# A change to a kernel

A Trainium2 kernel in Tile. Each change is traced through the code before it is run; then its result is given, and at the end why.

## The inputs

From the reference program:

~~~python
D_MODEL = 1024
BATCH = 1
SEQ = 256
DEPTH = 2
D_MIX = D_MODEL
HEAD_DIM = 64
DIFF_HEADS = D_MIX // 256
DIFF_QK_DIM = HEAD_DIM
DIFF_V_DIM = 2 * HEAD_DIM
DSA_HEADS = D_MIX // 256
DSA_DIM = HEAD_DIM
IDX_HEADS = D_MIX // 128
IDX_DIM = HEAD_DIM
FOX_HEADS = D_MIX // 256
FOX_DIM = HEAD_DIM
DIFF_WIDTH = DIFF_HEADS * DIFF_V_DIM
DSA_WIDTH = DSA_HEADS * DSA_DIM
FOX_WIDTH = FOX_HEADS * FOX_DIM
DSA_TOPK_MAX = 256
Q_BLOCK = 128
ROPE_THETA = 10000.0
LN_EPS = 1e-5
SUBLN_EPS = 1e-5
NEG_INF = -1e30
DEEPNORM_ALPHA = (2 * DEPTH) ** 0.25
DEEPNORM_BETA = (8 * DEPTH) ** -0.25
IDX_WEIGHT_SCALE = (IDX_HEADS * IDX_DIM) ** -0.5
VALUE_COLS = ('diff_v', 'dsa_v', 'fox_v')
IN_WIDTH = sum(n for _, n in IN_SPLITS)
CTX_LEN = 256
GRID_W = 64
EPS = 1e-6
D_CONV = 512
CONV_WIDTH = 31
GLA_HEADS = 4
GLA_DK = 64
GLA_DV = 128
GLA_QK = GLA_HEADS * GLA_DK
GLA_V = GLA_HEADS * GLA_DV
GLA_RANK = 16
GLA_GATE_NORM = 16.0
GLA_CHUNK = 64
ATT_HEADS = 8
ATT_KV_HEADS = 2
ATT_HD = 64
def setup_inputs(seed=0):
    out = dict(first_inputs(seed))
    for name, value in second_inputs(seed + 1).items():
        if name != "x":
            out[name + "_2"] = value
    return out
def setup_inputs(seed=0):
    import zlib
    import numpy as np
    out = dict(_drawn_inputs(seed))
    spreads = {}
    factors = {'b_f': 64.0,
     'lam_q1': 4.398,
     'lam_k1': 4.757,
     'lam_q2': 5.287,
     'g_subln': 8.0,
     'norm_g_2': 8.0,
     'b_mod_2': 6.679,
     'b_in_2': 8.0,
     'conv_dw_b_2': 8.0,
     'conv_ln_g_2': 8.0,
     'conv_ln_b_2': 8.0,
     'gla_b_gate_2': 8.0,
     'gla_norm_g_2': 8.0,
     'q_norm_g_2': 8.0,
     'k_norm_g_2': 8.0}
    for name, (base, spread) in spreads.items():
        noise = np.random.default_rng([zlib.crc32(name.encode()), seed]).standard_normal(out[name].shape)
        drawn = base * np.exp(spread * noise) if base else spread * noise
        out[name] = jnp.asarray(drawn.astype(out[name].dtype))
    for name, factor in factors.items():
        out[name] = (out[name] * factor).astype(out[name].dtype)
    return out
~~~

## The kernel

This version passes the check below. Parts that the changes do not touch are left out, as marked.

~~~python
import math
from contextlib import ExitStack
import numpy as np
import concourse.bass as bass
import concourse.tile as tile
from concourse import mybir
from concourse._compat import with_exitstack
F32 = mybir.dt.float32
F32R = mybir.dt.float32r
BF = mybir.dt.bfloat16
I32 = mybir.dt.int32
AF = mybir.ActivationFunctionType
# ... lines 13 to 44 left out
def pack(w, units):
    parts = []
    for _, k0, kk, cols in units:
        blk = w.reshape(-1, 128, w.shape[1])[k0:k0 + kk]
        blk = np.concatenate([blk[:, :, a:a + n] for a, n in cols], axis=2)
        parts.append(np.ascontiguousarray(blk.transpose(1, 0, 2)).reshape(-1))
    return np.concatenate(parts)
def unit_table(prefix, units, base):
    t = []
    for key, _, kk, cols in units:
        n = ncols(cols)
        t.append((prefix + key, base, kk, n))
        base += 128 * kk * n
    return t, base
def bc(ap, shape):
    return ap.to_broadcast(shape)
# ... lines 61 to 76 left out
        t = g.sp.tile([128, kk * n], F32, name=f'wr_{key}', tag='wraw', bufs=g.RAW)
# ... lines 78 to 87 left out
        wh = g.sp.tile([128, kk * n], F32R, name=f'wh_{key}', tag='wh', bufs=g.WB)
# ... lines 89 to 127 left out
def split_out(g, hi, lo, src, scale=1.0, scalar_ap=None):
    nc = g.nc
    sc = scalar_ap if scalar_ap is not None else scale
    nc.scalar.activation(hi, src, AF.Copy if scalar_ap is None else AF.Identity, scale=sc)
    return nc.vector.scalar_tensor_tensor(lo, src, sc, hi.bitcast(F32), op0=OP.mult, op1=OP.subtract)
def softmax_rows(g, ps, nh, K, scale, name):
# ... lines 134 to 137 left out
    nc.vector.tensor_scalar(nb, mx, -scale, None, op0=OP.mult)
    return nb
def block1(g, l, xTh, xTl, xtok, W, last, extra=lambda c: None, pre_out=lambda: None, hold=None, each=lambda tb: None):
    nc, sp, pp = g.nc, g.sp, g.pp
    li = 0.8 - 0.6 * math.exp(-0.3 * l)
    P = lambda n: g.par(f'{n}{l}')
    idf, idb, msk = g.idf, g.idb, g.causal
    tbs = [slice(0, 128), slice(128, 256)]
    def gemm(key, n, post, nch=4, seq=False, fill=None):
        ps = [pp.tile([128, 512], F32, name=f'g{l}{key}{tb}', tag='gm', bufs=g.GM) for tb in range(2)]
        def part(tb, js):
            for j in js:
                wh, wl = W.get(f'{l}{key}{j}')
                nk = wh.shape[1]
                for kk in range(nk):
                    k = nk * j + kk
# ... lines 154 to 163 left out
    def rope(ps, c0, nh, dst, tb, name):
        src = ps[:, c0:c0 + 64 * nh].rearrange("p (h d) -> p h d", d=64)
        cos, sin = g.rope1[:, tb, 0, :], g.rope1[:, tb, 1, :]
        t = g.t2([128, 8, 64], name + 'rt')
        nc.vector.tensor_mul(t[:, :nh, 0:32], src[:, :, 32:64], sin[:, None, 0:32].to_broadcast([128, nh, 32]))
        nc.vector.tensor_mul(t[:, :nh, 32:64], src[:, :, 0:32], sin[:, None, 32:64].to_broadcast([128, nh, 32]))
        nc.vector.tensor_mul(dst, src, cos[:, None, :].to_broadcast([128, nh, 64]))
        nc.vector.tensor_add(dst, dst, t[:, :nh])
    def transp(src, n, dst, name, eng):
        ps = pp.tile([128, 4, 128], F32, name=name + 'tp', tag='at', bufs=g.AT)
        for i in range(n):
            nc.tensor.transpose(ps[:, i, :], src[:, i * 128:(i + 1) * 128], idf)
# ... lines 176 to 186 left out
    av = fvn[:, 768:896].rearrange("p (a b) -> p a b", a=2)
    selw = [fvn[:, 896 + 128 * i:1024 + 128 * i].bitcast(BF) for i in range(2)]
    ff = sp.tile([128, 2, 4], F32, name=f'ff{l}', tag='ff', bufs=1)
    def post_a(ps, tb):
        ra = g.t2([128, 8, 64], f'ra{l}{tb}')
        rope(ps, 0, 6, ra[:, 0:6], tb, f'a{l}{tb}')
        r2 = g.t2([128, 4, 64], f'rb{l}{tb}')
        nc.vector.tensor_copy(r2.rearrange("p (a b) d -> p a b d", a=2),
                              ra[:, 4:6, None, :].to_broadcast([128, 2, 2, 64]))
        nc.scalar.copy(av[:, tb, :], ps[:, 384:448])
        nc.vector.tensor_scalar(aw[:, tb, :], ps[:, 448:456], float(512 ** -0.5), None, op0=OP.mult)
        nc.vector.tensor_copy(ff[:, tb, :], ps[:, 456:460])
        pt = pp.tile([128, 4, 128], F32, name=f'at{l}{tb}', tag='at', bufs=g.AT)
        for i in range(2):
            nc.tensor.transpose(pt[:, i, :], ra[:, 2 * i:2 * i + 2, :].rearrange("p a d -> p (a d)"), idf)
        for i in range(2):
            nc.tensor.transpose(pt[:, 2 + i, :], r2[:, 2 * i:2 * i + 2, :].rearrange("p a d -> p (a d)"), idf)
        nc.scalar.copy(aT[:, :, tbs[tb]], pt)
    def post_rope(ps, tb, dst, nm):
        r = g.t2([128, 8, 64], f'{nm}{l}{tb}')
        rope(ps, 0, 8, r, tb, f'{nm}{l}{tb}')
        transp(r.rearrange("p h d -> p (h d)"), 4, dst[:, :, tbs[tb]], f'{nm}{l}{tb}', 'a')
    def idx_scores(tb):
        K = 128 * (tb + 1)
        acc = g.t2([128, 2, 256], f'ia{l}{tb}')
# ... lines 212 to 214 left out
        for hs in [range(p + o, p + o + 2 * hpb, 2) for o in range(0, 8, 2 * hpb) for p in range(2)]:
            ps = pp.tile([128, hpb, K], F32, name=f'is{l}{tb}{hs[0]}', tag='at', bufs=g.AT)
# ... lines 217 to 219 left out
            rl = g.t2([128, hpb, K], f'ir{l}{tb}{hs[0]}')
# ... lines 221 to 233 left out
        wk = g.t2([128, 2, 256], f'wk{l}{tb}')
# ... lines 235 to 245 left out
    def attend(tb, nh, score, v_of, width, name, out):
        K = 128 * (tb + 1)
        nk = tb + 1
        sums = sp.tile([128, nh], F32, name=name + 'su', tag='su', bufs=4)
        po = pp.tile([128, nh, width], F32, name=name + 'po', tag='at', bufs=g.AT)
        for hs in (range(0, nh, 2), range(1, nh, 2)):
            n, h0 = len(hs), hs[0]
            ps = pp.tile([128, n, K], F32, name=f'{name}s{h0}', tag='at', bufs=g.AT)
# ... lines 254 to 257 left out
            for j, h in enumerate(hs):
                nc.scalar.activation(e[:, j, :], ps[:, j, :], AF.Exp, bias=nb[:, j:j + 1], scale=0.125,
                                     accum_out=sums[:, h:h + 1])
            pT = pp.tile([128, n, nk, 128], F32, name=f'{name}t{h0}', tag='at', bufs=g.AT)
            for j in range(n):
                for b in range(nk):
                    nc.tensor.transpose(pT[:, j, b, :], e[:, j, tbs[b]], idf)
            eT = g.tq([128, n, nk, 128], f'{name}T{h0}')
            nc.scalar.copy(eT, pT)
            for j, h in enumerate(hs):
                for b in range(nk):
                    nc.tensor.matmul(po[:, h, :], eT[:, j, b, :], v_of(h, b), start=b == 0, stop=b == nk - 1)
        out(po, sums)
    def mask_causal(ps):
        nc.tensor.matmul(ps, idb, msk, start=False, stop=True)
    def dsa(tb, sel):
# ... lines 274 to 277 left out
        def out(po, sums):
            rc = sp.tile([128, 4], F32, name=f'drc{l}{tb}', tag='rc', bufs=4)
            nc.vector.reciprocal(rc, sums)
            nc.vector.tensor_mul(mixed[:, tb, 512:768].rearrange("p (h d) -> p h d", d=64), po,
                                 rc[:, :, None].to_broadcast([128, 4, 64]))
        attend(tb, 4, score, lambda h, b: av[:, b, :], 64, f'da{l}{tb}', out)
# ... lines 284 to 288 left out
    def scalars():
        lam = P('lam')
        ls = sp.tile([128, 2], F32, name=f'ls{l}', tag='ls', bufs=1)
        scr = g.t2([128, 64], f'lscr{l}')
# ... lines 293 to 303 left out
    def diff(tb, nlam):
        K, nk = 128 * (tb + 1), tb + 1
        po = pp.tile([128, 4, 128], F32, name=f'dfo{l}{tb}', tag='at', bufs=g.AT)
# ... lines 307 to 309 left out
        for h0 in range(0, 4, hpg):
            es, nbs = [], []
            for m in range(2):
                r = slice(64 * m, 64 * m + 64)
                ps = pp.tile([128, hpg, K], F32, name=f'df{l}{tb}{h0}{m}', tag='at', bufs=g.AT)
                for j in range(hpg):
                    for b in range(nk):
# ... lines 317 to 321 left out
                for j in range(hpg):
                    nc.scalar.activation(e[:, j, :], ps[:, j, :], AF.Exp, bias=nb[:, j:j + 1], scale=0.125,
                                         accum_out=sums[:, h0 + j, m:m + 1])
                es.append(e)
            hsl = slice(h0, h0 + hpg)
            nc.vector.reciprocal(rcs[:, hsl, :], sums[:, hsl, :])
            pT = pp.tile([128, hpg, nk, 128], F32, name=f'dft{l}{tb}{h0}', tag='at', bufs=g.AT)
            for j in range(hpg):
# ... lines 330 to 332 left out
                nc.vector.scalar_tensor_tensor(es[0][:, j, :], es[1][:, j, :], c, es[0][:, j, :], op0=OP.mult, op1=OP.add)
                for b in range(nk):
                    nc.tensor.transpose(pT[:, j, b, :], es[0][:, j, tbs[b]], idf)
            eT = g.tq([128, hpg, nk, 128], f'dfT{l}{tb}{h0}')
            nc.scalar.copy(eT, pT)
            for j in range(hpg):
                h = h0 + j
                for b in range(nk):
                    nc.tensor.matmul(po[:, h, :], eT[:, j, b, :], dv[:, b, 128 * h:128 * h + 128], start=b == 0,
                                     stop=b == nk - 1)
        ss = sp.tile([128, 4], F32, name=f'dss{l}{tb}', tag='dss', bufs=2)
        sq = g.t2([128, 128], f'dsq{l}{tb}')
        for h in range(4):
            nc.scalar.activation(sq, po[:, h, :], AF.Square, scale=rcs[:, h, 0:1], accum_out=ss[:, h:h + 1])
# ... lines 347 to 349 left out
        nc.vector.tensor_mul(mixed[:, tb, 0:512].rearrange("p (h d) -> p h d", d=128), po,
                             f[:, :, None].to_broadcast([128, 4, 128]))
    def fox_gates():
        z = sp.tile([128, 8], F32, name=f'fz{l}', tag='fz', bufs=1)
        zf = z.rearrange("p (t h) -> p t h", t=2)
        nc.vector.tensor_add(zf, ff, P('bf')[:, None, :].to_broadcast([128, 2, 4]))
# ... lines 356 to 361 left out
        nc.vector.reciprocal(s, s)
# ... lines 363 to 371 left out
        ps = pp.tile([4, 256], F32, name=f'fc{l}', tag='at', bufs=g.AT)
# ... lines 373 to 376 left out
    def fox(tb):
# ... lines 378 to 383 left out
        def out(po, sums):
            rc = sp.tile([128, 4], F32, name=f'frc{l}{tb}', tag='rc', bufs=4)
            nc.vector.reciprocal(rc, sums)
            nc.vector.tensor_mul(mixed[:, tb, 768:1024].rearrange("p (h d) -> p h d", d=64), po,
                                 rc[:, :, None].to_broadcast([128, 4, 64]))
# ... lines 389 to 400 left out
    def silu(c, ps, tb):
        tg = g.t2([128, 512], f'tg{l}{c}{tb}')
        nc.scalar.activation(tg, ps, AF.Tanh, scale=0.5)
        nc.vector.scalar_tensor_tensor(gates[:, tb, 512 * c:512 * c + 512], tg, 1.0, ps, op0=OP.add, op1=OP.mult)
    def gate(c, tb):
        sg = gates[:, tb, 512 * c:512 * c + 512]
        nc.vector.tensor_mul(sg, sg, mixed[:, tb, 512 * c:512 * c + 512])
        pt = pp.tile([128, 4, 128], F32, name=f'mt{l}{c}{tb}', tag='at', bufs=g.AT)
        for i in range(4):
            nc.tensor.transpose(pt[:, i, :], sg[:, 128 * i:128 * i + 128], idf)
        split_out(g, mTh[:, 4 * c:4 * c + 4, tbs[tb]], mTl[:, 4 * c:4 * c + 4, tbs[tb]], pt, 0.5, sc['g'] if c == 0 else None)
# ... lines 412 to 424 left out
        I=lambda: gemm('I', 512, lambda ps, tb: silu(1, ps, tb)),
# ... lines 426 to 454 left out
    def norm(tb):
        y = mixed[:, tb, :]
        nm = sp.tile([128, 1], F32, name=f'nm{l}{tb}', tag='nm', bufs=2)
        nc.vector.tensor_scalar(nm, s2[tb][:, 0:1], s2[tb][:, 1:2], -1.0 / 1024, op0=OP.add, op1=OP.mult)
        sq = g.t2([128, 1024], f'lsq{l}{tb}', BF)
# ... lines 460 to 462 left out
        for c in range(2):
            cs = slice(512 * c, 512 * c + 512)
            nc.vector.tensor_scalar(y[:, cs], y[:, cs], nm, r, op0=OP.add, op1=OP.mult)
            pt = pp.tile([128, 4, 128], F32, name=f'yt{l}{tb}{c}', tag='at', bufs=g.AT)
            for i in range(4):
                nc.tensor.transpose(pt[:, i, :], y[:, 512 * c + 128 * i:512 * c + 128 * i + 128], idf)
            ks = slice(4 * c, 4 * c + 4)
            if last:
                for i in range(4):
                    k = 4 * c + i
                    nc.scalar.activation(nxT[:, k, tbs[tb]], pt[:, i, :], AF.Identity, scale=lg[:, k:k + 1],
                                         bias=lb[:, k:k + 1])
            else:
                x32 = g.t2([128, 4, 128], f'x32{l}{tb}{c}')
                for i in range(4):
                    k = 4 * c + i
                    nc.vector.tensor_scalar(x32[:, i, :], pt[:, i, :], lg[:, k:k + 1], lb[:, k:k + 1],
# ... lines 480 to 511 left out
for _n, _w in (('val', 512), ('glu', 512), ('cg', 512), ('gq', 256), ('gk', 256), ('gv', 512), ('gg', 512), ('lf', 16),
               ('lb', 16), ('aq', 512), ('ak', 128), ('av', 128), ('ag', 512), ('m1', 1024), ('m2', 1024), ('m3', 1024)):
# ... lines 514 to 523 left out
def units_in2():
# ... lines 525 to 530 left out
    akv = [O2['ak'], (O2['lf'][0], 32), O2['av']]
# ... lines 532 to 555 left out
def mod_unit(g, l, W, c, whole=False):
    nc, sp, pp = g.nc, g.sp, g.pp
# ... lines 558 to 573 left out
    pt = pp.tile([128, 4, 2], F32, name=f'modt{l}{c}', tag='at', bufs=g.AT)
    for i in range(4):
        nc.tensor.matmul(pt[:, i, :], r[:, 128 * i:128 * i + 128], g.idf[0:2, 0:2] if whole else g.sel4, start=True, stop=True)
    nc.vector.tensor_add(g.mod[l][:, 4 * c:4 * c + 4, :], pt,
                         g.bmod[l][:, 4 * c:4 * c + 4, None].to_broadcast([128, 4, 2]))
    if c in (2, 3):
        k = slice(4 * (c - 2), 4 * (c - 2) + 4)
        nc.vector.scalar_tensor_tensor(g.modA[l][:, k], g.mod[l][:, 4 * c:4 * c + 4, :], 1.0,
                                       g.ng[l][:, k, None].to_broadcast([128, 4, 2]), op0=OP.add, op1=OP.mult)
def norm_prep(g, l, seqs, hT, a, n):
    nc, sp, pp = g.nc, g.sp, g.pp
    nm = f'np{l}{seqs[0][1]}{a}'
    nb, ns = n // 128, len(seqs)
    ss = pp.tile([128, ns * nb], F32, name=nm + 'ss', tag='at', bufs=g.AT)
    nk = 512 // n
    for j, (sT, w) in enumerate(seqs):
        pr = g.t2([128, 2, 256], f'{nm}pr{j}')
        for i in range(8 // nk):
            q = g.t2([128, nk, n], f'{nm}q{j}{i}')
            nc.scalar.activation(q, sT[:, nk * i:nk * i + nk, a:a + n], AF.Square)
            p = pr[:, i % 2, 0:n]
            if i < 2:
                nc.vector.tensor_add(p, q[:, 0], q[:, 1])
            else:
                nc.vector.tensor_add(q[:, 0], q[:, 0], q[:, 1])
                nc.vector.tensor_add(p, p, q[:, 0])
            if nk == 4:
                nc.vector.tensor_add(q[:, 2], q[:, 2], q[:, 3])
                nc.vector.tensor_add(p, p, q[:, 2])
        for b in range(nb):
            c = nb * j + b
            for i in range(2):
                nc.tensor.matmul(ss[:, c:c + 1], pr[:, i, 128 * b:128 * b + 128], g.ones[:, 0:1], start=i == 0, stop=i == 1)
    y = rsqrt(g, ss, ns * nb, 1.0 / 1024, 1e-6, nm)
    rb = pp.tile([128, ns * n], F32, name=nm + 'rb', tag='at', bufs=g.AT)
    for c in range(ns * nb):
        nc.tensor.matmul(rb[:, 128 * c:128 * c + 128], y[:, c:c + 1].to_broadcast([128, 128]), g.idf, start=True, stop=True)
    for j, (sT, w) in enumerate(seqs):
        ts = slice(256 * w + a, 256 * w + a + n)
        for k in range(0, 8, nk):
            x = g.t2([128, nk, n], f'{nm}x{j}{k}')
            for i in range(nk):
                sh = g.mod[l][:, k + i, w:w + 1]
                hh, hl = (t[(k + i) // 4][:, (k + i) % 4, ts] for t in hT)
                nc.vector.scalar_tensor_tensor(x[:, i], sT[:, k + i, a:a + n], g.modA[l][:, k + i, w:w + 1],
                                               rb[:, n * j:n * j + n], op0=OP.mult, op1=OP.mult)
                nc.scalar.activation(hh, x[:, i], AF.Identity, bias=sh)
                nc.vector.scalar_tensor_tensor(hl, x[:, i], sh, hh.bitcast(F32), op0=OP.add, op1=OP.subtract)
def new_hT(g, l):
    return [[g.k8([128, 4, 512], f'hT{s}{i}_{l}', F32R) for i in range(2)] for s in 'hl']
def block2(g, l, hT, res_of, W, out=None, fill=lambda i: None):
    nc, sp, pp = g.nc, g.sp, g.pp
    full = l == 0
    T0, NT = (0, 512) if full else (256, 256)
    TB = range(4) if full else range(2, 4)
    tks = slice(T0, 512)
    idf = g.idf
    b_all, hb = g.bin[l], g.hbin[l]
    blk = lambda n, i: slice(BLK[n] + i, BLK[n] + i + 1)
    t2 = lambda nm, w=512, dt=F32: g.t2([128, w], f'{nm}_{l}', dt)
    k8 = lambda nm, sh, dt=F32: g.k8(sh, f'{nm}_{l}', dt)
    tgt = lambda nm: sp.tile([128, NT], F32, name=f'{nm}_{l}', tag='tg', bufs=TG)
    hTh, hTl = hT
    def fm(key, ts=tks):
        wh, wl = W.get(f'{l}{key}')
        n = ts.stop - ts.start
        ps = pp.tile([128, 512], F32, name=f'f{l}{key}', tag='gm', bufs=g.GM)
        for k in range(8):
            mm3(nc, ps[:, :n], wh[:, k], wl[:, k], hTh[k // 4][:, k % 4, ts], hTl[k // 4][:, k % 4, ts], k == 0, k == 7)
        return ps[:, :n]
    def tm(key, nch, tbs, n, post, seq=False):
        ps = {tb: pp.tile([128, 512], F32, name=f't{l}{key}{tb}', tag='gm', bufs=g.GM) for tb in tbs}
        def part(tb, js):
            c = slice(128 * tb, 128 * tb + 128)
            for j in js:
                wh, wl = W.get(f'{l}{key}{j}')
                for kk in range(wh.shape[1]):
                    k = (3 if nch == 3 else 2) * j + kk
                    mm3(nc, ps[tb][:, :n], hTh[k // 4][:, k % 4, c], hTl[k // 4][:, k % 4, c], wh[:, kk], wl[:, kk],
                        k == 0, k == 7)
        h = 0 if seq else nch // 2
        for j in range(h):
            for tb in tbs:
                part(tb, [j])
        for tb in tbs:
            part(tb, range(h, nch))
            post(ps[tb][:, :n], tb)
    def row(nm, n, parts=128):
        t = sp.tile([parts, n], F32, name=f'{nm}_{l}', tag='row', bufs=g.ROW)
        g.after(nc.sync.dma_start(t, g.rowsrc[nm](l)), W.last)
# ... lines 664 to 671 stand in the diff
    nc.gpsimd.memset(lrT[32:33, :], 1.0)
    qtok = k8('qtok', [128, NT // 128, 512])
    rs = sp.tile([128, 4, 8], F32, name=f'rs{l}', tag='rs', bufs=1)
    def qk_sq(src, nh, ss, nm):
        sq = t2(nm + 'sq', 64 * nh)
        nc.scalar.activation(sq, src, AF.Square)
        nc.vector.tensor_reduce(ss, sq.rearrange("p (h d) -> p h d", d=64), axis=AX.X, op=OP.add)
    def rope2(x, nh, tb, which, nm):
        cos, sin = g.rope2[l][:, which, 0, tb], g.rope2[l][:, which, 1, tb]
        t = t2(nm + 'rt', 64 * nh)
        v5 = lambda a: a.rearrange("p (h a f d) -> p h a f d", a=2, f=2, d=16)
        s4 = sin.rearrange("p (a f d) -> p a f d", a=2, f=2)
        for f in range(2):
            nc.vector.tensor_mul(v5(t)[:, :, :, f, :], v5(x)[:, :, :, 1 - f, :],
                                 s4[:, None, :, f, :].to_broadcast([128, nh, 2, 16]))
        x3 = x.rearrange("p (h d) -> p h d", d=64)
        nc.vector.tensor_mul(x3, x3, cos[:, None, :].to_broadcast([128, nh, 64]))
        nc.vector.tensor_add(x, x, t)
    def gain(x, nh, which):
        x3 = x.rearrange("p (h d) -> p h d", d=64)
        nc.vector.tensor_mul(x3, x3, g.qkg[l][:, which, None, :].to_broadcast([128, nh, 64]))
    kss = sp.tile([128, 8], F32, name=f'kss{l}', tag='kss', bufs=1)
    kbs = []
    def post_k(ps, tb):
        kl = t2(f'kb{tb}', 160)
        nc.vector.tensor_add(kl, ps[:, 0:160], akvb[:, 0:160])
        nc.vector.tensor_add(av2[:, tb, :, 0:64], ps[:, 160:288].rearrange("p (a d) -> p a d", a=2),
                             akvb[:, 160:288].rearrange("p (a d) -> p a d", a=2))
        kb = kl[:, 0:128]
        pt = pp.tile([32, 128], F32, name=f'lrt{l}{tb}', tag='at', bufs=g.AT)
        nc.tensor.transpose(pt, kl[:, 128:160], idf)
        nc.scalar.copy(lrT[0:32, 128 * tb:128 * tb + 128], pt)
        qk_sq(kb, 2, kss[:, 2 * tb:2 * tb + 2], f'k{tb}')
        ksl = kss[:, 2 * tb:2 * tb + 2]
        ky = rsqrt(g, ksl, 2, 1.0 / 64, 1e-6, f'kn{l}{tb}')
        k3 = kb.rearrange("p (h d) -> p h d", d=64)
        nc.vector.tensor_mul(k3, k3, ky[:, :, None].to_broadcast([128, 2, 64]))
        if tb < 2:
            gain(kb, 2, 1)
        else:
            rope2(kb, 2, tb - 2, 1, f'k{tb}')
        kd = t2(f'kd{tb}', 256)
        nc.vector.tensor_copy(kd.rearrange("p (a b d) -> p a b d", a=2, b=2), k3[:, :, None, :].to_broadcast([128, 2, 2, 64]))
        pt = pp.tile([128, 2, 128], F32, name=f'akt{l}{tb}', tag='at', bufs=g.AT)
        for i in range(2):
            nc.tensor.transpose(pt[:, i, :], kd[:, 128 * i:128 * i + 128], idf)
        ts = slice(128 * tb, 128 * tb + 128)
        nc.scalar.copy(k12[:, 0, :, ts], pt)
        nc.scalar.copy(k12[0:64, 1, :, ts], pt[0:64])
        nc.vector.tensor_sub(k12[64:128, 0, :, ts], pt[64:128], k12[64:128, 0, :, ts].bitcast(F32))
    def post_q(ps, tb):
        qb = t2(f'qb{tb}')
        nc.vector.tensor_add(qb, ps, aqb)
        qsl = rs[:, tb, :]
        qk_sq(qb, 8, qsl, f'q{tb}')
        y = rsqrt(g, qsl, 8, 1.0 / 64, 1e-6, f'qn{l}{tb}')
        nc.vector.tensor_scalar(qsl, y, 0.125, None, op0=OP.mult)
        if tb < 2:
            gain(qb, 8, 0)
        else:
            rope2(qb, 8, tb - 2, 0, f'q{tb}')
        nc.vector.tensor_mul(qtok[:, tb - TB[0]].rearrange("p (h d) -> p h d", d=64), qb.rearrange("p (h d) -> p h d", d=64),
                             qsl[:, :, None].to_broadcast([128, 8, 64]))
    aoT = k8('aoT', [128, 4, NT])
    tm('AKV', 3, (0, 1), 288, post_k)
    fill(0)
    tm('AKV', 3, (2, 3), 288, post_k, seq=full)
    if full:
        tm('AQ', 4, (0, 1), 512, post_q)
    tm('AQ', 4, (2, 3), 512, post_q, seq=full)
    NS = NT // 256
    upad, ucv = [], []
    for i in range(4):
        pv = fm(f'Va{i}')
        pg = fm(f'Vb{i}')
        up = sp.tile([128, NS, 286], F32, name=f'up{l}{i}', tag='up', bufs=g.UP)
        upad.append(up)
        nc.gpsimd.memset(up[:, :, 0:15], 0.0)
        nc.gpsimd.memset(up[:, :, 271:286], 0.0)
        tg = tgt(f'vt{i}')
        nc.scalar.activation(tg, pg, AF.Tanh, scale=0.5, bias=hb[:, blk('glu', i)])
        nc.vector.tensor_scalar(tg, tg, 0.5, 0.5, op0=OP.mult, op1=OP.add)
        nc.vector.scalar_tensor_tensor(up[:, :, 15:271], pv.rearrange("p (s t) -> p s t", t=256),
                                       b_all[:, blk('val', i)], tg.rearrange("p (s t) -> p s t", t=256), op0=OP.add,
                                       op1=OP.mult)
    dw = g.dw[l]
    def conv_taps():
        for i in range(4):
            ucv.append(sp.tile([128, NT], F32, name=f'ucv{l}{i}', tag='up', bufs=g.UP))
            o = ucv[i].rearrange("p (s t) -> p s t", t=256)
            for j in range(31):
                src = upad[i][:, :, j:j + 256]
                if j == 0:
                    yield nc.vector.tensor_scalar(o, src, dw[:, i, 0:1], g.dwb[l][:, i:i + 1], op0=OP.mult, op1=OP.add)
                else:
                    yield nc.vector.scalar_tensor_tensor(o, src, dw[:, i, j:j + 1], o, op0=OP.mult, op1=OP.add)
    taps = conv_taps()
    def some_taps(n, anchor):
        for _ in range(n):
            t = next(taps, None)
            if t is not None:
                g.after(t, anchor)
    def scores(tb, kv):
        nm = f'at{l}{tb}{kv}'
        K = 256 if tb < 2 else 512
        q = qtok[:, tb - TB[0]].rearrange("p (h d) -> p h d", d=64)
        qd = g.t2([128, 4, 2, 64], nm + 'qd')
        nc.scalar.copy(qd, q[:, 4 * kv:4 * kv + 4, None, :].to_broadcast([128, 4, 2, 64]))
        pq = pp.tile([128, 4, 128], F32, name=nm + 'q', tag='at', bufs=g.AT)
        for h in range(4):
            nc.tensor.transpose(pq[:, h, :], qd[:, h].rearrange("p a d -> p (a d)"), idf)
        q1 = g.tq([128, 4, 128], nm + 'q1', F32R)
        q2 = g.tq([128, 4, 128], nm + 'q2', F32R)
        nc.scalar.copy(q1, pq)
        nc.vector.tensor_sub(q2[0:64], pq[0:64], q1[0:64].bitcast(F32))
        mx = sp.tile([128, 4], F32, name=nm + 'mx', tag='mx', bufs=6)
        yield q1, q2
        n = 512 // K
        for h in range(0, 4, n):
            ps = pp.tile([128, n, K], F32, name=f'{nm}s{h}', tag='at', bufs=g.AT)
            for j in range(n):
                nc.tensor.matmul(ps[:, j, :], q1[:, h + j, :], k12[:, 0, kv, 0:K], start=True, stop=False)
                nc.tensor.matmul(ps[:, j, :], q2[0:64, h + j, :], k12[0:64, 1, kv, 0:K], start=False, stop=True)
            nc.vector.tensor_reduce(mx[:, h:h + n], ps, axis=AX.X, op=OP.max)
            if h + n < 4:
                yield
        ms = sp.tile([128, 2, 4], F32R, name=nm + 'ms', tag='nb', bufs=6)
        nc.vector.tensor_scalar(ms[:, 0], mx, -1.0, None, op0=OP.mult)
        nc.vector.scalar_tensor_tensor(ms[:, 1], mx, -1.0, ms[:, 0].bitcast(F32), op0=OP.mult, op1=OP.subtract)
        pm = pp.tile([8, 128], F32, name=nm + 'mt', tag='at', bufs=g.AT)
        nc.tensor.transpose(pm, ms.bitcast(F32).rearrange("p a h -> p (a h)"), idf)
        some_taps(TAPS[l], nc.vector.tensor_mul(q2[64:72], pm[:, None, :].to_broadcast([8, 4, 128]),
                                                g.hm[0:8, :, None].to_broadcast([8, 4, 128])))
        yield
# ... lines 806 to 812 stand in the diff
            nc.tensor.matmul(pe, k12[:, 0, kv, bs], q1, start=True, stop=False)
# ... lines 814 to 827 stand in the diff
        nxt = scores(tb, kv)
        qs = next(nxt)
        for st in range(4):
            next(prev, None)
            next(nxt, None)
        prev = weigh(tb, kv, *qs)
    for _ in prev:
        pass
    qkT = k8('qkT', [128, 4, 512])
    for mb in range(2):
        ps = fm(f'GK{mb}', ts=slice(0, 512))
        nc.scalar.activation(qkT[:, 2 + mb, :], ps, AF.Identity, bias=b_all[:, blk('gk', mb)])
    for mb in range(2):
        ps = fm(f'GQ{mb}')
        nc.scalar.activation(qkT[:, mb, tks], ps, AF.Identity, scale=0.125, bias=g.bq8[l][:, mb:mb + 1])
    gv = k8('gv', [128, 4, 512])
    for t in ((0, 1), (2, 3)):
        tm('GV', 4, t, 512, lambda ps, tb: nc.vector.tensor_add(gv[:, tb, :], ps, gvb), seq=t[0] == 0)
    st2 = g.t2([128, 2, 2, 128], f'sts{l}')
    sts = [st2[:, d] for d in range(2)]
    def gla(part):
        need_o = full or part == 1
        tsl = slice(256 * part, 256 * part + 256)
        gw = k8(f'gw{part}', [128, 2048]) if part else gw0
        of = gw[:, 0:1024].rearrange("p (t h e) -> p t h e", t=2, h=4)
        la = [t2(f'la{part}{tb}') for tb in range(2)]
        me = [t2(f'me{part}{tb}') for tb in range(2)]
        for tb in range(2):
            z = pp.tile([128, 512], F32, name=f'z{l}{part}{tb}', tag='at', bufs=g.AT)
            c = 256 * part + 128 * tb
            nc.tensor.matmul(z, lrT[:, c:c + 128], wup, start=True, stop=True)
            nc.vector.tensor_scalar(la[tb], z, 0.0, None, op0=OP.min)
            nc.vector.scalar_tensor_tensor(me[tb], la[tb], 2.0, z, op0=OP.mult, op1=OP.subtract)
            ex = nc.scalar.activation(me[tb], me[tb], AF.Exp)
        for tb in range(2):
            ln = nc.scalar.activation(me[tb], me[tb], AF.Ln, bias=1.0)
            g.after(ln, ex)
            nc.vector.tensor_sub(la[tb], la[tb], me[tb])
        for d in range(2):
            nm = f'gl{l}{part}{d}'
            cum = pp.tile([128, 2, 256], F32, name=nm + 'cum', tag='at', bufs=g.AT)
            for pr in range(2):
                for tb in range(2):
                    c0 = 256 * d + 128 * pr
                    nc.tensor.matmul(cum[:, pr, 128 * tb:128 * tb + 128], la[tb][:, c0:c0 + 128], g.gmask[:, d, :],
                                     start=True, stop=True)
            last = sp.tile([128, 2, 4], F32, name=nm + 'last', tag='glast', bufs=2)
            cum4 = cum.rearrange("p r (c t) -> p r c t", t=64)
            nc.vector.tensor_copy(last, cum4[:, :, :, 0 if d else 63])
            dec = sp.tile([128, 2, 4], F32, name=nm + 'dec', tag='gdec', bufs=2)
            nc.scalar.activation(dec, last, AF.Exp, scale=1.0 / 16)
            r3 = lambda t: t.rearrange("p (r t) -> p r t", r=2)
            ks = t2(nm + 'ks')
            nc.vector.tensor_sub(ks.rearrange("p (r c t) -> p r c t", r=2, c=4),
                                 last[:, :, :, None].to_broadcast([128, 2, 4, 64]), cum4)
            nc.scalar.activation(ks, ks, AF.Exp, scale=1.0 / 16)
            nc.vector.tensor_mul(r3(ks), r3(ks), qkT[:, 2:4, tsl])
            if need_o:
                qi, ki = r3(t2(nm + 'qi')), r3(t2(nm + 'ki'))
                nc.scalar.activation(qi, cum, AF.Exp, scale=1.0 / 16)
                nc.scalar.activation(ki, cum, AF.Exp, scale=-1.0 / 16)
                nc.vector.tensor_mul(qi, qi, qkT[:, 0:2, tsl])
                nc.vector.tensor_mul(ki, ki, qkT[:, 2:4, tsl])
            pt = pp.tile([128, 2, 2, 128], F32, name=nm + 'ktp', tag='at', bufs=g.AT)
            for tb in range(2):
                for pr in range(2):
                    nc.tensor.transpose(pt[:, tb, pr, :], r3(ks)[:, pr, 128 * tb:128 * tb + 128], idf)
            kt = t2(nm + 'kt').rearrange("p (a b c) -> p a b c", a=2, b=2)
            nc.scalar.copy(kt, pt)
            pc = [pp.tile([128, 2, 2, 128], F32, name=f'{nm}c{par}', tag='at', bufs=g.AT) for par in range(2)]
            for par in range(2):
                r = slice(64 * par, 64 * par + 64)
                for tb in range(2):
                    for h in range(4):
                        pr, hf = divmod(h, 2)
                        nc.tensor.matmul(pc[par][64 * hf:64 * hf + 64, tb, pr, :], kt[r, tb, pr, 64 * hf:64 * hf + 64],
                                         gv[r, 2 * part + tb, 128 * h:128 * h + 128], start=True, stop=True)
            order = [3, 2, 1, 0] if d else [0, 1, 2, 3]
            S = gw[:, 1024:1792].rearrange("p (i r e) -> p i r e", i=3, r=2)
            before = [sts[d] if part else None] + [S[:, i] for i in range(3)]
# ... lines 908 to 921 left out
            for hf in range(2):
                pa = pp.tile([128, 4, 128], F32, name=f'{nm}a{hf}', tag='at', bufs=g.AT)
# ... lines 924 to 928 left out
                a = t2(f'{nm}am{hf}').rearrange("p (a c) -> p a c", a=4)
                nc.vector.tensor_mul(a, pa, g.gmask[:, d, None, :].to_broadcast([128, 4, 128]))
                am.append(a)
            for hf in range(2):
                po = pp.tile([128, 2, 2, 128], F32, name=f'{nm}o{hf}', tag='at', bufs=g.AT)
                r = slice(64 * hf, 64 * hf + 64)
                for tb in range(2):
                    for pr in range(2):
                        h = 2 * pr + hf
                        nc.tensor.matmul(po[:, tb, pr, :], am[hf][:, 2 * tb + pr, :],
                                         gv[:, 2 * part + tb, 128 * h:128 * h + 128], start=True, stop=True)
                        for cp in range(2):
                            c = 2 * tb + cp
                            S0 = before[order.index(c)]
                            if S0 is not None:
                                nc.tensor.matmul(po[64 * cp:64 * cp + 64, tb, pr, :], qi[r, pr, 64 * c:64 * c + 64],
                                                 S0[r, pr, :], start=False, stop=True, skip_group_check=True)
                dst = of.rearrange("p t (r f) e -> p t r f e", f=2)[:, :, :, hf, :]
                if d == 0:
                    nc.scalar.copy(dst, po)
                else:
                    nc.vector.tensor_add(dst, dst, po)
        if not need_o:
            return
        nm = f'gn{l}{part}'
        ss = sp.tile([128, 8], F32, name=nm + 'ss', tag='gss', bufs=2)
        sq = t2(nm + 'sq', 128)
# ... lines 956 to 958 left out
        for tb in range(2):
            nc.vector.tensor_mul(of[:, tb], of[:, tb], y[:, 4 * tb:4 * tb + 4, None].to_broadcast([128, 4, 128]))
            pt = pp.tile([128, 4, 128], F32, name=f'{nm}t{tb}', tag='at', bufs=g.AT)
            for h in range(4):
                nc.tensor.transpose(pt[:, h, :], of[:, tb, h, :], idf)
            c = 256 * part + 128 * tb - T0
            nc.scalar.activation(goT[:, :, c:c + 128], pt, AF.Copy, scale=g.ggn[l])
    def gate_split(n, src, scale, q, yh, yl):
        for f in range(4):
# ... lines 968 to 970 left out
            nc.scalar.activation(tg, ps, AF.Tanh, scale=0.5, bias=hb[:, blk(n, f)])
# ... lines 972 to 979 left out
            some_taps(TAPG, split_out(g, yh[:, f, :], yl[:, f, :], tg, scale))
    def yk8(n):
        return [k8(f'y{s}{n}', [128, 4, NT], F32R) for s in 'hl']
    def branch(bi, n, o, yh, yl, ntaps):
        for i in range(4):
            for mb in range(2):
# ... lines 986 to 988 left out
                nc.scalar.activation(tg, pm, AF.Tanh, scale=0.5, bias=hb[:, blk(n, f)])
                if mb == 0:
                    sg = [tg]
                else:
                    sg.append(tg)
# ... lines 994 to 1007 left out
    def conv_finish():
# ... lines 1009 to 1011 left out
        for tb in range(NT // 128):
            pt = pp.tile([128, 4, 128], F32, name=f'cvt{l}{tb}', tag='at', bufs=g.AT)
            for f in range(4):
                nc.tensor.transpose(pt[:, f, :], ucv[f][:, 128 * tb:128 * tb + 128], idf)
            st = sp.tile([128, 6], F32, name=f'cvs{l}{tb}', tag='cvs', bufs=4)
            nc.vector.bn_stats(st, pt.rearrange("p f t -> p (f t)"))
# ... lines 1018 to 1020 left out
            n = t2(f'cvn{tb}')
            nc.vector.tensor_scalar(n, pt.rearrange("p f t -> p (f t)"), mv[:, 0:1], y, op0=OP.subtract, op1=OP.mult)
            ns.append(n)
        for f in range(4):
            pt = pp.tile([128, NT], F32, name=f'cvb{l}{f}', tag='at', bufs=g.AT)
            for tb in range(NT // 128):
                nc.tensor.transpose(pt[:, 128 * tb:128 * tb + 128], ns[tb][:, 128 * f:128 * f + 128], idf)
            tz = t2(f'cvz{f}', NT)
            nc.scalar.activation(tz, pt, AF.Tanh, scale=g.hclg[l][:, f:f + 1], bias=g.hclb[l][:, f:f + 1])
            nc.vector.tensor_scalar(ucv[f], pt, g.clg[l][:, f:f + 1], g.clb[l][:, f:f + 1], op0=OP.mult, op1=OP.add)
# ... lines 1031 to 1036 left out
    gate_split('ag', lambda f: aoT[:, f, :], 1.0, q, yh, yl)
# ... lines 1038 to 1056 left out
    for f in range(8):
        wh, wl = W.get(f'{l}o{f}')
        ps = pp.tile([128, 512], F32, name=f'po{l}{f}', tag='gm', bufs=g.GM)
# ... lines 1060 to 1091 left out
    same = (i[:, None] // 64) == (i[None, :] // 64)
# ... lines 1093 to 1112 left out
def par2(inp):
# ... lines 1114 to 1121 left out
    out.append(np.stack([fm(inp['c_ctx_2']), fm(inp['c_2'][0])], axis=2).reshape(128, 16))
    return np.ascontiguousarray(np.concatenate(out, axis=1))
def rowpar(inp):
    out = [inp['ln_g'][0], inp['ln_b'][0]]
    b = inp['b_in_2']
    for l in range(2):
        out += [b[l][O2['gv'][0]:][:512], b[l][O2['aq'][0]:][:512], b[l][O2['ak'][0]:][:128], b[l][O2['lf'][0]:][:32],
                b[l][O2['av'][0]:][:128]]
# ... lines 1130 to 1155 left out
    for nm, w in lst:
# ... lines 1157 to 1161 left out
def setup(ctx, tc, ins):
# ... lines 1163 to 1165 left out
    cp = g.cp = ctx.enter_context(tc.tile_pool(name="cst", bufs=1))
    g.pp = ctx.enter_context(tc.tile_pool(name="psum", bufs=4, space=PSUM))
    sp = g.sp = ctx.enter_context(tc.tile_pool(name="act", bufs=1))
    g.GM, g.AT, g.RAW, g.WB, g.ROW, g.K8, g.T2, g.UP, g.TE, g.TQ = KN
    g.k8 = lambda shape, name, dt=F32: sp.tile(shape, dt, name=name, tag='k8', bufs=g.K8)
    g.te = lambda shape, name, dt=F32: sp.tile(shape, dt, name=name, tag='te', bufs=g.TE)
    g.tq = lambda shape, name, dt=F32: sp.tile(shape, dt, name=name, tag='tq', bufs=g.TQ)
    g.t2 = lambda shape, name, dt=F32: sp.tile(shape, dt, name=name, tag='t2', bufs=g.T2)
    g.dram = ctx.enter_context(tc.tile_pool(name="dram", bufs=1, space=bass.MemoryType.DRAM))
    nosync = mybir.DependencyInfo(mybir.DependencyClass.NoSync, mybir.DependencyReason.DATA)
    g.after = lambda a, b: tc.add_manual_dep(a.ins, b.ins.name, nosync, reason="one engine, this order")
# ... lines 1177 to 1179 left out
    g.idf, g.ones, g.sel4, g.hm = v['ident'], v['ones'], v['sel4'][0:4], v['hm']
# ... lines 1181 to 1184 left out
def setup1(g, ins, W):
    nc = g.nc
    v = {}
    def load(nm, lst, more=0):
# ... lines 1189 to 1195 left out
    nc.vector.tensor_copy(g.idb, g.idf)
# ... lines 1197 to 1208 left out
    g.lnrow = ins['rowp'][0:2048][None, :].to_broadcast([128, 2048])
def setup_mod(g, ins, W):
    nc, cp = g.nc, g.cp
    pt = cp.tile([128, width(PAR2)], F32, name="par2")
    d = nc.sync.dma_start(pt, ins['par2'])
    if W.loads:
        g.after(d, W.last)
    v = views(pt, PAR2)
# ... lines 1217 to 1223 left out
    nc.scalar.activation(t, v['cc'], AF.Tanh, scale=0.5)
# ... lines 1225 to 1230 left out
def setup2(g, ins):
# ... lines 1232 to 1238 left out
    for l in L:
# ... lines 1240 to 1243 left out
        g.hbin.append(scaled(g.bin[l], 0.5, 'hbin'))
        g.bq8.append(scaled(g.bin[l][:, BLK['gq']:BLK['gq'] + 2], 0.125, 'bq8'))
        g.hclg.append(scaled(g.clg[l], 0.5, 'hclg'))
        g.hclb.append(scaled(g.clb[l], 0.5, 'hclb'))
        g.ggn.append(scaled(v[f'ggn{l}'], 0.5, 'hggn'))
        g.rope2.append(None)
    g.rowsrc = {}
    rp = ins['rowp']
    for i, (n, o, w) in enumerate((('gvb', 0, 512), ('aqb', 512, 512), ('akvb', 1024, 288))):
        g.rowsrc[n] = lambda l, o=o, w=w: rp[2048 + 1312 * l + o:2048 + 1312 * l + o + w][None, :].to_broadcast([128, w])
    g.rowsrc['wup'] = lambda l: ins['wup'][l]
def rope2_tables(g, l):
    nc = g.nc
    r = g.t2([128, 2, 2, 2, 64], f'rope2_{l}')
# ... lines 1258 to 1287 left out
    for w, nm, kk in (('wc', 'oc', 4), ('wg', 'og', 4), ('wa', 'oa', 4), ('wo', 'o', 8)):
# ... lines 1289 to 1294 left out
def program(ctx, tc, ins, out, parts=(1, 2)):
# ... lines 1296 to 1298 left out
    for l in range(2):
        t = table(ins[f'wm_{l}'], f'{l}', units_mod())
        mods.append([t[4 * c:4 * c + 4] for c in MORDER])
# ... lines 1302 to 1314 left out
    for l in range(2):
        t2 = tables2(ins, l)
        o = [t2[f'{l}{k}'] for k in ORDER2]
# ... lines 1318 to 1325 left out
    def loaded(src, nm, key=None):
# ... lines 1327 to 1343 left out
    if 1 in parts:
# ... lines 1345 to 1348 left out
        block1(g, 1, *st, W, True, lambda c: mod(0, c), ctx_prep, xs.append, x_prep)
    else:
        g.load_cst()
        nc.vector.tensor_copy(g.idb, g.idf)
# ... lines 1353 to 1356 left out
        xs.append(loaded(ins['xt'], 'xres'))
# ... lines 1358 to 1370 left out
def kernel(**inputs):
# ... lines 1372 to 1376 left out
    ins = {k[3:-5]: nc.dram_tensor(k, a.shape, mybir.dt.from_np(a.dtype), kind="ExternalInput").ap()
# ... lines 1378 to 1384 left out
~~~

## The check

Each version is built for the chip and then run in the instruction-level simulator with its race detector on. The run must end, and the outputs must be finite and agree with the reference within bounds. A version can fail by a data race, a semaphore race, a deadlock, NaN or inf, wrong values, a read of memory that it has not written, or a refusal by the build. The simulator fills memory that was never written with NaN and refuses most reads of bytes that still belong to an earlier tile. Tile gives a tile its slot at its first write; tiles of one tag take their slots in the order in which the code first writes them, while other ready work may be reordered; a deadlock over slots is found when the kernel is built.

## Change 1, to the kernel above

~~~diff
--- before.py
+++ after.py
@@ -664,8 +664,8 @@
         return t
     akvb, aqb, gvb, wup = row('akvb', 288), row('aqb', 512), row('gvb', 512), row('wup', 512, 33)
     av = k8('av', [128, 2048])
-    av2 = av[:, 0:1024].rearrange("p (t a d) -> p t a d", t=4, a=2)
-    nc.gpsimd.memset(av2[:, :, :, 64:128], 2.0)
+    av2 = av[:, 0:528].rearrange("p (t a d) -> p t a d", t=4, a=2)
+    nc.gpsimd.memset(av2[:, :, :, 64:65], 1.0)
     k12 = k8('k12', [128, 2, 2, 512], F32R)
     nc.vector.tensor_copy(k12[64:72, 1], g.ones[64:72, 0:1, None].to_broadcast([8, 2, 512]))
     lrT = sp.tile([33, 512], F32, name=f'lrT{l}', tag='lrT', bufs=1)
@@ -806,7 +806,7 @@
     def weigh(tb, kv, q1, q2):
         nm = f'at{l}{tb}{kv}'
         nk = 2 if tb < 2 else 4
-        po = pp.tile([128, 4, 128], F32, name=nm + 'po', tag='at', bufs=g.AT)
+        po = pp.tile([128, 4, 66], F32, name=nm + 'po', tag='at', bufs=g.AT)
         for b in range(nk):
             bs = slice(128 * b, 128 * b + 128)
             pe = pp.tile([128, 4, 128], F32, name=f'{nm}e{b}', tag='at', bufs=g.AT)
@@ -814,14 +814,20 @@
             nc.tensor.matmul(pe, k12[0:72, 1, kv, bs], q2[0:72], start=False, stop=True)
             e = g.te([128, 4, 128], f'{nm}x{b}')
             nc.scalar.activation(e, pe, AF.Exp)
-            nc.tensor.matmul(po, av2[:, b, kv, :], e, start=b == 0, stop=b == nk - 1)
+            for h in range(4):
+                nc.tensor.matmul(po[:, h, 0:65], e[:, h, :], av2[:, b, kv, 0:65], start=b == 0 and h == 0, stop=b == nk - 1,
+                                 skip_group_check=True)
             if b < nk - 1:
                 yield
-        rc = t2(nm + 'rc').rearrange("p (h t) -> p h t", t=128)
-        nc.vector.reciprocal(rc[0:64], po[64:128])
+        rc = sp.tile([128, 4, 1], F32, name=nm + 'rc', tag='rc', bufs=4)
+        nc.vector.reciprocal(rc, po[:, :, 64:65])
+        o = t2(nm + 'o', 256)
+        nc.vector.tensor_mul(o.rearrange("p (h d) -> p h d", d=64), po[:, :, 0:64], rc.to_broadcast([128, 4, 64]))
+        pt = pp.tile([128, 2, 128], F32, name=nm + 'ot', tag='at', bufs=g.AT)
+        for i in range(2):
+            nc.tensor.transpose(pt[:, i, :], o[:, 128 * i:128 * i + 128], idf)
         c = 128 * tb - T0
-        for f in range(2):
-            nc.vector.tensor_mul(aoT[64 * f:64 * f + 64, 2 * kv:2 * kv + 2, c:c + 128], po[0:64, f::2, :], rc[0:64, f::2, :])
+        nc.scalar.activation(aoT[:, 2 * kv:2 * kv + 2, c:c + 128], pt, AF.Copy, scale=0.5)
         yield
     prev = iter(())
     for tb, kv in [(tb, kv) for tb in TB for kv in range(2)]:
~~~

### Trace

1. The diff, hunk by hunk.
 - Hunk 1: `av2` becomes a view of `av[:, 0:528]` as t=4, a=2, so d=66. The GpSimd memset fills only column 64 of each block, with 1.0 in place of 2.0 over 64 columns.
 - Hunk 2a: `po` shrinks to `[128, 4, 66]`, tag 'at'.
 - Hunk 2b: the single `po` matmul becomes four per b, with `e[:, h, :]` stationary and `av2[:, b, kv, 0:65]` moving, and the start flag only at b=0, h=0.
 - Hunk 2c: `rc` moves from tag 't2' to tag 'rc', as `[128,4,1]`. `o` takes a 't2' slot of 256 columns. A new `pt` uses tag 'at'. ScalarE writes `aoT` with scale 0.5.

2. View arithmetic. 4·2·66 = 528, so the rearrange divides exactly. Block (t,a) starts at 66·(2t+a). The first is at 0, a middle one (2,0) at 264, and the last (3,1) at 462, ending at 528 within 2048. No block overlaps another.

3. Who writes the bytes that the matmul reads? `post_k` writes `av2[:, tb, :, 0:64]` for tb 0 to 3 through `tm('AKV', 3, (0, 1)...)` and `(2, 3)`, in both layers. The memset writes column 64. Column 65 is never written, but the moving operand stops at `0:65`. GpSimd and VectorE touch disjoint columns of SBUF. No NaN enters here.

4. Operand shapes. `e[:, h, :]` has 128 key partitions and 128 query columns; `av2[:, b, kv, 0:65]` has 128 key partitions and 65 columns. A matmul gives lhsT.T @ rhs, so the output is 128 queries by 65, matching `po[:, h, 0:65]`. Both operands are F32, since `te` and `k8` default to F32. `po` takes 4·66·4 = 1056 bytes, inside one 2048-byte bank. The last slice ends at element 3·66+65 = 263 of 264.

5. Do four groups in one bank destroy each other's sums? The Trainium skill's PSUM page says that the start flag clears the written bits over the whole 2 KiB bank on the quadrants written, while a matmul without it overwrites where the bit is clear and adds where it is set.
 - b=0, h=0: bits of the bank cleared, columns 0:65 overwritten and set.
 - b=0, h=1: no start; columns 66:131 have clear bits, so they are overwritten whatever the slot's former tenant left. h=2 and h=3 likewise, at 132 and 198.
 - b=1, every h: bits set, so it adds.
 - b=nk-1 (1 for tb<2, 3 otherwise): adds and stops.
 No second start strikes the bank. Other tiles cannot share it, because PSUM tiles are padded to a bank.

6. Could h=1 be issued ahead of h=0, losing its bits to the later start? All four wait on the same `e` and the same `po` slot, so h=0 becomes ready no later than h=1 and comes first in the code. The same skill page says that matmuls land in issue order. For b=1, each matmul writes the columns its b=0 partner wrote, which is a tracked dependency. The printed lines offer nothing that delays h=0 alone. Code order favours the correct result.

7. The interleave. `weigh` yields between b steps while `scores` writes other 'at' tiles. Those starts fall in other banks, so the open `po` keeps its bits. For nk=4 the yields number 3 plus a final one, matching four `next(prev, None)` calls; the tail runs on the fourth. For nk=2 it runs on the second. The last generator is drained by `for _ in prev`.

8. Normalisation. `po[:, :, 64:65]` holds the sum of e times 1.0, per query and head. `reciprocal` writes `rc` with shape `[128,4,1]`, and `tensor_mul` takes one PSUM input and one SBUF input, which VectorE permits. Formerly the 2.0 columns gave 1/(2·sum); now 1/sum is followed by scale=0.5 in the copy. 0.5·v/sum is the value in both versions. The tanh gating that expects half is still served.

9. Head placement. Before, f in {0,1} and chunk i took head 2i+f into partitions 64f to 64f+63. Now `o` columns 128i to 128i+127 hold heads 2i and 2i+1; after the transpose, head 2i+f sits at partition 64f+d of `pt[:, i, :]`. For i=1, f=1, d=5: `o` column 197, partition 69, and the old code put `po[5, 3, :]` at partition 69 of chunk 1. They agree. Query tokens remain the free axis, and `c` is unchanged, running from 0 to 384 when full and from 0 to 128 otherwise.

10. Is `o` fully written before the transpose? The multiply covers 4·64 = 256 columns. The transpose takes `[128,128]` F32 with the F32 identity. `pt` takes 1024 bytes, one bank. ScalarE reads PSUM and writes SBUF, both legal.

11. Slots and deadlock. `rc` of block1 is `[128,4]` under the same tag with bufs=4, also 16 bytes, so the pool does not grow. 't2' keeps one tile per tail, now smaller. Each new 'at' tile `pt` needs a slot: `po` is released by the reciprocal and the multiply, neither of which waits for `pt`. Tiles of `scores` are released by their own reduction or copies, which precede `pt`. The release of `o` waits on the transposes into `pt`, and the slot of `pt` on earlier readers. No edge points backward.

12. Does another reader depend on the old `av` extent? `av2` is read only in `weigh` in the printed lines; the definition of `gw0` is left out. Were it to reuse `av`, `of` is wholly written by the d=0 copy before the addition, so the smaller fill would expose nothing in `of`.

13. Cross-engine access to the `po` bank: VectorE reads follow the last matmul by tile dependencies on the ranges written, and its slot is reused only after those reads. TensorE's `pt` lies in another bank from any live `po`. This closes without a conflict.

14. Weighing: no failure is established. The riskiest access is the non-start write of h=1 to 3 into a recycled bank; `start=b == 0 and h == 0` issued first closes it. The expected outcome is agreement with the reference.

Verdict before the run: it passes the check (chance of passing: 88 in 100).

### Result

The version passed the check.

## Why change 1 passed

A near version deadlocked:

~~~text
DeadlockException: Deadlock detected!
Tile lrT1_8591 (needed by I-8592, InstMemset from kernel.py::672) is waiting for a slot of tag 'lrT' of pool 'act' (bufs=1); all of that tag's slots are held by lrT0_3960.
Tile at020x2_5115 (needed by I-5116, InstActivation from kernel.py::817) is waiting for a slot of tag 'te' of pool 'act' (bufs=2); all of that tag's slots are held by at020x0_5097, at020x1_5106.
Tile wh_0m3_5_5998 (needed by I-6000, InstTensorCopy from kernel.py::90) is waiting for a slot of tag 'wh' of pool 'act' (bufs=5); all of that tag's slots are held by wh_0m3_2_5855, wh_0m3_3_5888, wh_0m3_4_5965, wh_0oa0_5822, wh_0oa1_5932.
[cut]
~~~

From that version to this one:

~~~diff
--- before.py
+++ after.py
@@ -808,5 +808,4 @@
         nk = 2 if tb < 2 else 4
         po = pp.tile([128, 4, 66], F32, name=nm + 'po', tag='at', bufs=g.AT)
-        es = []
         for b in range(nk):
             bs = slice(128 * b, 128 * b + 128)
@@ -816,10 +815,9 @@
             e = g.te([128, 4, 128], f'{nm}x{b}')
             nc.scalar.activation(e, pe, AF.Exp)
-            es.append(e)
+            for h in range(4):
+                nc.tensor.matmul(po[:, h, 0:65], e[:, h, :], av2[:, b, kv, 0:65], start=b == 0 and h == 0, stop=b == nk - 1,
+                                 skip_group_check=True)
             if b < nk - 1:
                 yield
-        for h in range(4):
-            for b in range(nk):
-                nc.tensor.matmul(po[:, h, 0:65], es[b][:, h, :], av2[:, b, kv, 0:65], start=b == 0, stop=b == nk - 1)
         rc = sp.tile([128, 4, 1], F32, name=nm + 'rc', tag='rc', bufs=4)
         nc.vector.reciprocal(rc, po[:, :, 64:65])
~~~

The easy place to break is how long each `e` stays live. `g.te` draws on tag 'te', which the message gives as bufs=2, while `nk` is 4 for tb of 2 or more. Here the loop `for h in range(4)` consumes `e` right after its exponential, inside the b loop. Its last reader therefore comes in the code before the next 'te' tile is first written.

The near version kept tiles in `es` and ran every `po` matmul after the b loop. With nk=2, two slots suffice. With nk=4, `at020x2` (layer 0, tb 2, kv 0) needs a third slot while `at020x0` and `at020x1` hold both, and their last readers, the h=3 matmuls, come in the code behind the h=0 matmul that reads `at020x2` and write the same `po` bank. The message names exactly these tiles. The waits of `lrT1` and `wh_0m3_5` are likely consequences. The slot rule comes from the message and the stated Tile behaviour.

Moving the matmuls inward makes b the outer loop, so four column ranges accumulate in one bank at once. By the PSUM skill page, a start at h=1 would clear the bits of h=0, and b=1 would then overwrite. `start=b == 0 and h == 0` prevents this; the variant without `h == 0` is not run.

On a chip. No chip run of this version is shown, and a pass in the simulator leaves that open.

The trace in hindsight. The forecast was right. Step 5 decided the values: one start per `po` bank, fresh columns overwritten at b=0 and added to afterwards. Steps 8 and 9 recount correctly, including column 197 to partition 69 and the factor 0.5.

Step 11 is incomplete: it follows 'rc', 't2' and 'at' but never counts 'te', the tag on which the near version deadlocked. Its closing claim holds here because in the code each `e` is read before the next is written. Step 6 rested partly on code order. Step 12 touched the left-out `gw0` and closed conditionally.

To carry over. When a matmul over several blocks is regrouped, count how many exponential tiles are live before their last reader against the tag's bufs at the largest nk. If moving the block loop outward leaves several accumulations open in one PSUM bank on the same quadrants, check that only the first matmul there carries the start.
